# A change to a kernel

A Trainium2 kernel in raw Bass for eight cores. Each change is traced through the code before it is run; then its result is given, and at the end why.

## The inputs

From the reference program:

~~~python
D_MODEL = 2048
BATCH = 16
SEQ = 256
DEPTH = 1
DEC_BATCH = 2
DEC_SEQ = 1024
GRID_W = 64
N_DIR = 2
A_W = D_MODEL // 2
B_W = D_MODEL - A_W
DK_A = 128
DV_A = 128
H_A = A_W // DV_A
DV_B = 256
DK_B = DV_B // 2
H_B = B_W // DV_B
CONV_W = 3
CHUNK = 64
FFN = 4 * D_MODEL
EPS = 1e-6
SPLIT_SIZES = (3 * A_W, A_W, N_DIR * H_A, N_DIR * H_A,
               H_B * DK_B, H_B * DK_B, B_W, B_W, N_DIR * H_B, N_DIR * H_B)
PROJ_W = sum(SPLIT_SIZES)
def setup_inputs(seed: int = 0) -> dict:
    key = jax.random.key(seed)
    ks = jax.random.split(key, 32)
    nrm = jax.random.normal
    d = D_MODEL
    dt = jnp.exp(jax.random.uniform(ks[17], (DEPTH, N_DIR, H_A), minval=np.log(1e-3), maxval=np.log(1e-1)))
    return {
        'x_prompt': nrm(ks[0], (BATCH, SEQ, d), jnp.float32),
        'x_sample': nrm(ks[1], (DEC_BATCH, DEC_SEQ, d), jnp.float32),
        'state_delta': 0.05 * nrm(ks[2], (DEC_BATCH, DEPTH, N_DIR, H_A, DK_A, DV_A), jnp.float32),
        'state_mlstm_C': 0.1 * nrm(ks[3], (DEC_BATCH, DEPTH, N_DIR, H_B, DK_B, DV_B), jnp.float32),
        'state_mlstm_n': 0.1 * nrm(ks[4], (DEC_BATCH, DEPTH, N_DIR, H_B, DK_B), jnp.float32),
        'state_mlstm_m': 0.5 * nrm(ks[5], (DEC_BATCH, DEPTH, N_DIR, H_B), jnp.float32),
        'c': nrm(ks[6], (DEC_BATCH, d), jnp.float32),
        'c_ctx': nrm(ks[7], (d,), jnp.float32),
        'w_ada': 0.5 * d ** -0.5 * nrm(ks[8], (DEPTH, d, 6 * d), jnp.float32),
        'b_ada': 0.01 * nrm(ks[9], (DEPTH, 6 * d), jnp.float32),
        'norm_mix_pre': 1.0 + 0.05 * nrm(ks[10], (DEPTH, d), jnp.float32),
        'norm_mix_post': 1.0 + 0.05 * nrm(ks[11], (DEPTH, d), jnp.float32),
        'norm_ffn_pre': 1.0 + 0.05 * nrm(ks[12], (DEPTH, d), jnp.float32),
        'norm_ffn_post': 1.0 + 0.05 * nrm(ks[13], (DEPTH, d), jnp.float32),
        'w_in': d ** -0.5 * nrm(ks[14], (DEPTH, d, PROJ_W), jnp.float32),
        'conv_w': CONV_W ** -0.5 * nrm(ks[15], (DEPTH, 3 * A_W, CONV_W), jnp.float32),
        'a_log': jnp.log(jax.random.uniform(ks[16], (DEPTH, N_DIR, H_A), minval=1.0, maxval=16.0)),
        'dt_bias': dt + jnp.log(-jnp.expm1(-dt)),
        'norm_a': 1.0 + 0.05 * nrm(ks[18], (DEPTH, DV_A), jnp.float32),
        'mlstm_ibias': -1.0 + 0.1 * nrm(ks[19], (DEPTH, N_DIR, H_B), jnp.float32),
        'mlstm_fbias': jax.random.uniform(ks[20], (DEPTH, N_DIR, H_B), minval=3.0, maxval=6.0),
        'norm_b': 1.0 + 0.05 * nrm(ks[21], (DEPTH, DV_B), jnp.float32),
        'w_out': d ** -0.5 * nrm(ks[22], (DEPTH, d, d), jnp.float32),
        'w_ffn1': d ** -0.5 * nrm(ks[23], (DEPTH, d, FFN), jnp.float32),
        'w_ffn2': FFN ** -0.5 * nrm(ks[24], (DEPTH, FFN, d), jnp.float32),
    }
~~~

## The kernel

This version passes the check below. Parts that the changes do not touch are left out, as marked.

~~~python
import numpy as np
import concourse.bass as bass
import concourse.mybir as mybir
from concourse.bass_utils import run_bass_kernel_spmd
F32 = mybir.dt.float32
BF16 = mybir.dt.bfloat16
F32R = mybir.dt.float32r
AF = mybir.ActivationFunctionType
ALU = mybir.AluOpType
AX = mybir.AxisListType
D = 2048
KC = 16
NT = 1024
NTILE = 8
# ... lines 15 to 24 left out
P_COND, P_BADA, P_NRM, P_CW, P_NAB, P_FLG, P_GP, P_SM, P_MR, NPRM = 0, 16, 112, 176, 248, 251, 253, 301, 309, 312
def make_consts():
# ... lines 27 to 42 left out
    offs, o = {}, 0
    for n in CNAMES:
        offs[n] = (o, c[n].shape[1])
        o += c[n].shape[1]
    return np.ascontiguousarray(np.concatenate([c[n] for n in CNAMES], axis=1)), offs
def fill_of(it):
# ... lines 49 to 66 left out
    if it >= 9:
        g += [(3, 1 + 2 * j, 'f2', ('eb', it - 9, j)) for j in range(4)]
    return sorted(g, key=lambda x: x[0:2])
def count_fill():
    n = {'f0': 0, 'f1': 0, 'f2': 0}
# ... lines 72 to 74 left out
            pos[g] = n[b]
            bank[g] = b
            n[b] += 1
    return pos, bank
# ... lines 79 to 85 stand in the diff
            at = (8 * it + s, 7)
            if g[0] in col and g[2] == 0:
                w.append((('in', col[g[0]] + g[1]), at))
            elif g[0] == 'bq' and g[2] == 0:
                w.append((('in', 32 + g[1]), at))
            elif g[0] == 'bk' and g[2] == 0:
                w.append((('in', 36 + g[1]), at))
            elif g[0] in ('bv0', 'bv1') and g[2] == 0:
                w.append((('in', 40 + 2 * g[1] + int(g[0][2])), at))
            elif g[0] in ('bo0', 'bo1') and g[2] == 0:
                w.append((('in', 48 + 2 * g[1] + int(g[0][2])), at))
# ... lines 97 to 128 left out
def build():
    nc = bass.Bass("TRN2", target_bir_lowering=False)
    cat, offs = make_consts()
    NCF = cat.shape[1]
    def din(name, shape):
        return nc.dram_tensor(name, list(shape), F32, kind="ExternalInput").ap()
    def dout(name, shape):
        return nc.dram_tensor(name, list(shape), F32, kind="ExternalOutput").ap()
    xT = din("xT", [D, NT])
    prm = din("prm", [128, NPRM])
    cst = din("cst", [128, NCF])
# ... lines 140 to 143 left out
    w_gate = din("w_gate", [128, 16 * 48])
# ... lines 145 to 147 left out
    st_m = dout("st_m", [8, 4])
    scr_t = nc.dram_tensor("scr_fm", [32, NT], F32)
    scr = scr_t.ap()
    SEMS = {}
    def sem(name):
        if name not in SEMS:
            SEMS[name] = nc.alloc_semaphore(name=name)
        return SEMS[name]
    def sb(name, shape, dtype):
        return nc.alloc_sbuf_tensor(name, list(shape), dtype)
    scopes = []
    def sbs(name, shape, dtype):
        g = nc.sbuf_tensor(name, list(shape), dtype)
        h = g.__enter__()
        scopes[-1].append(g)
        return h
    def close_scope():
        for g in reversed(scopes.pop()):
            g.__exit__(None, None, None)
    CF = sb("cf", [128, NCF], F32)
    PR = sb("prmt", [128, NPRM], F32)
    ONESB = sb("onesb", [128, 128], BF16)
    IDB = sb("identb", [128, 128], BF16)
    EPSC = sb("epsc", [128, 2], F32)
    WB = [sb("wb%d" % i, [128, 16, 128], BF16) for i in range(NR)]
    yT = sb("yT", [128, KC, NT], BF16)
    modT = sb("modT", [128, 96], F32)
    a1 = sb("a1", [128, KC], F32)
# ... lines 176 to 178 left out
    sT = sb("sT", [128, KC], BF16)
    scopes.append([])
    hT = sbs("hT", [128, KC, NT], BF16)
# ... lines 182 to 184 left out
    EMF = sbs("emf", [128, 32], F32)
    negA = sbs("negA", [128, 16], F32)
    EG = sbs("eg", [128, NTILE, 2, 24], F32)
    DS = sbs("ds", [128, NTILE, 104], F32)
    OSS = sbs("oss", [128, NTILE], F32)
    JNK = sbs("jnk", [128, 2, 256], BF16)
    scopes.append([])
    X = sbs("x", [128, KC, NT], F32)
    SQX = [sbs("sqx%d" % i, [128, NT], BF16) for i in range(2)]
# ... lines 194 to 220 stand in the diff
    STG = [sbs("stg%d" % i, [128, 2, 128], F32) for i in range(2)]
    CIN = [sbs("cin%d" % i, [128, 2, 257], F32) for i in range(2)]
    scopes.append([])
    RAW = [sbs("raw%d" % i, [128, NT], F32) for i in range(2)]
    Y3 = [sbs("ycv%d" % i, [128, NT], F32) for i in range(3)]
    VSB = sbs("vsb", [128, NT], BF16)
# ... lines 227 to 232 stand in the diff
    WT = [sbs("wt%d" % i, [128, 2, 128], BF16) for i in range(2)]
    ATT = [sbs("att%d" % i, [128, 2, 128], BF16) for i in range(3)]
    QG = [sbs("qg%d" % i, [128, 2, 128], BF16) for i in range(3)]
    KD = [sbs("kd%d" % i, [128, 2, 128], BF16) for i in range(3)]
# ... lines 237 to 247 left out
    SD = [sbs("sd%d" % i, [128, 2, 128], F32) for i in range(2)]
# ... lines 249 to 293 left out
    PS = {n: nc.alloc_psum_tensor("ps_" + n, [128, 512], F32)
          for n in ('f0', 'f1', 'f2', 'k', 'i', 'j', 's0', 's1')}
    PSD = [PS['s0'], PS['s1']]
    PDC = [PS['i'], PS['j']]
    def cf(name):
        o, n = offs[name]
        return CF[:, o:o + n]
    def par(c0, n=1):
        return PR[:, c0:c0 + n]
    def wb(i):
        return WB[i % NR]
    def pcol(c0, c1, k):
        return PR[:, c0:c1].unsqueeze(1).to_broadcast([128, k, c1 - c0])
# ... lines 307 to 309 left out
        return t[:, ts[0]::ts[1] - ts[0], :] if ts[1] > ts[0] else t[:, ts[0]::ts[1] - ts[0], :][:, 0:2, :]
    def evacuated(e, g):
        e.wait_ge(sem(FBANK[g] + '_fr'), FPOS[g] + 1)
# ... lines 313 to 330 stand in the diff
        e.memset(EPSC[:, 1:2], 1.0).then_inc(sem('cons'), 1)
        for i in range(ADA1 + NR):
            if i >= NR:
# ... lines 334 to 341 stand in the diff
            if kc % 2 == 0:
                e.wait_ge(sem('sqa'), kc // 2 + 1)
            else:
                e.wait_ge(sem('sqd'), kc // 2 + 1)
            e.matmul(PS['i'][:], ONESB[:], SQX[kc % 2][:, 0:512], start=kc == 0, stop=kc == 15)
            e.matmul(PS['j'][:], ONESB[:], SQX[kc % 2][:, 512:1024], start=kc == 0, stop=kc == 15).then_inc(sem('nx'), 1)
        e.wait_ge(sem('st'), 1)
# ... lines 349 to 399 stand in the diff
        e.activation(sT[:], par(P_COND, 16), AF.Silu).then_inc(sem('st'), 1)
        for kc in range(0, 16, 2):
            if kc % 4 == 0:
                e.wait_ge(sem('x%d' % (kc // 4)), 16)
            if kc >= 2:
                e.wait_ge(sem('nx'), kc - 1)
            e.activation(SQX[0][:], X[:, kc, :], AF.Square).then_inc(sem('sqa'), 1)
        e.wait_ge(sem('nx'), 16)
        e.activation(RVX[:, 0:512], PS['i'][:], AF.Ln, scale=1.0 / D, bias=EPSC[:, 0:1]).then_inc(sem('lnx'), 1)
        e.activation(RVX[:, 512:1024], PS['j'][:], AF.Ln, scale=1.0 / D, bias=EPSC[:, 0:1]).then_inc(sem('lnx'), 1)
# ... lines 410 to 527 stand in the diff
        WAT.setdefault(WL[i - NR][1], []).append(i)
    FILL = {}
    for it in range(-1, 13):
# ... lines 531 to 537 stand in the diff
            if 0 <= m < NA:
                h, (t0, t1) = m // 8, tiles(m)
                if m >= 2:
                    e.wait_ge(sem('ga'), m - 1)
                    e.wait_ge(sem('geb'), m - 1)
                for d, t in ((0, t0), (1, t1)):
                    src = bass.AP(scr_t, (16 * d + 8 + h) * NT + t * 128, [[0, 128], [-8 * NT, 2], [1, 128]])
                    e.dma_start(BC[m % 2][:, d], src).then_inc(sem('bc%d' % (m % 2)), 16)
            if -4 <= n < 60 and n % 8 == 4:
                h = n // 8 + 1
                if h >= 2:
                    for d in range(2):
                        e.wait_ge(sem('sd%d' % d), 16 * (h - 2) + 2)
                e.dma_start(SD[h % 2][:], sdelta[:, h].rearrange("d p n -> p d n")).then_inc(sem('sdl%d' % (h % 2)), 16)
# ... lines 552 to 558 left out
            if 0 <= m < NA and m % 2 == 1:
                h, s, q = m // 8, m % 8, m // 2
                for d in range(2):
                    e.wait_ge(sem('sd%d' % d), 2 * m + 3)
# ... lines 563 to 570 left out
    def pool_mix(e):
        for n in SLOTS:
            it, s = n // 8, n % 8
            h = it + 1
            for u in range(8):
# ... lines 576 to 584 left out
                if 0 <= n < NA and u == 3:
# ... lines 586 to 592 left out
                    idb = cf('ident').unsqueeze(1).to_broadcast([128, 2, 128])
# ... lines 594 to 606 left out
                for i in WAT.get((n, u), []):
                    e.wait_ge(sem(WDONE[i - NR][0]), WDONE[i - NR][1])
                    key = WL[i][0]
                    e.dma_start(wb(i)[:].rearrange("p k n -> p (k n)"), wsrc[key[0]][key[1]]).then_inc(sem('w%d' % (i % NR)), 16)
    def pe_fill(e, n, u):
        it, s = n // 8, n % 8
        if it <= 10:
            for s0, u0, bank, g in fill_of(it):
# ... lines 615 to 629 left out
                elif kind == 'm':
# ... lines 631 to 644 left out
                    ins.then_inc(sem('w_done' if j < 7 else bank + '_ps'), 1)
        for g in FILL.get((n, u), []):
# ... lines 647 to 679 left out
            elif kind == 'btk':
# ... lines 681 to 683 left out
                for i in range(4):
                    t = 4 * half + i
                    ins = e.transpose(PS[bank][:, i * 128:i * 128 + 128], KBF[:, t * 128:t * 128 + 128], cf('ident'))
                ins.then_inc(sem(bank + '_ps'), 1)
            elif kind == 'btv':
                e.wait_ge(sem(bank + '_fr'), FPOS[g])
                evacuated(e, ('bv1', h, 0))
                evacuated(e, ('bv1', h, 1))
                pb = PS[bank][:].bitcast(BF16)
                for t in range(NTILE):
# ... lines 694 to 706 stand in the diff
                    if ci == 0:
                        e.wait_ge(sem('j_ev'), 7 * m + 7)
                    for d in range(2):
                        e.wait_ge(sem('sd%d' % d), c + 1)
                        e.matmul(PSD[d][:, 0:128], WT[m % 2][:, d, :], SAb[d][:], start=True, stop=True
                                 ).then_inc(sem('ws%d' % d), 1)
                if 0 <= m < NA and u % 4 == 2:
# ... lines 714 to 717 left out
                    for d in range(2):
                        po = slice(64 * (ci if d == 0 else 1 - ci), 64 * (ci if d == 0 else 1 - ci) + 64)
# ... lines 720 to 724 left out
                if NA <= m < NU and u % 4 == 1:
# ... lines 726 to 730 left out
                    for d in range(2):
                        ch = ci if d == 0 else 1 - ci
                        po, tk = slice(64 * ch, 64 * ch + 64), slice(ts[d] * 128, ts[d] * 128 + 128)
# ... lines 734 to 793 left out
                if NA <= m < NU and u == 1:
# ... lines 795 to 802 left out
                    for d in range(2):
                        tk = slice(ts[d] * 128, ts[d] * 128 + 128)
# ... lines 805 to 807 left out
    def act_mix(e):
        def evac_wait(g):
            e.wait_ge(sem(FBANK[g] + '_ps'), FPOS[g] + 1)
        for n in SLOTS:
            it, s = n // 8, n % 8
# ... lines 813 to 818 stand in the diff
                                 )._wait_ge(sem('i_mm'), 6 * m + k).then_inc(sem('i_ev'), 1)
                if 0 <= m < NA and k == 7:
                    if m >= 2:
                        for d in range(2):
                            e.wait_ge(sem('vn%d' % d), 2 * (m - 2) + 2)
                    e.activation(UU[m % 2][:], PS['i'][:, 0:256].rearrange("p (d n) -> p d n", d=2), AF.Copy
# ... lines 825 to 870 left out
                if NA <= m < NU and u % 4 == 3:
# ... lines 872 to 874 left out
                    for d in range(2):
                        ch = ci if d == 0 else 1 - ci
                        po = slice(64 * ch, 64 * ch + 64)
                        e.activation(HB[d][po, ts[d], :], PSD[d][po, 0:256], AF.Copy, scale=TM[d][po, 1:2]
                                     )._wait_ge(sem('tm%d' % d), c + 1).then_inc(sem('hb%d' % d), 1)
                if it <= 7 and u == 0 and 1 <= s <= 3 and h <= 7:
# ... lines 881 to 883 left out
                    e.activation(RAW[(3 * h + i) % 2][:, 512:1024], PS[FBANK[g]][:], AF.Copy).then_inc(sem(FBANK[g] + '_fr'), 1)
# ... lines 885 to 892 left out
                if it <= 7 and u == 4 and s <= 2 and h <= 7:
# ... lines 894 to 898 left out
                    e.activation(RAW[(3 * h + i) % 2][:, 0:512], PS[FBANK[g]][:], AF.Copy).then_inc(sem(FBANK[g] + '_fr'), 1)
# ... lines 900 to 911 left out
                for kind, i, at in (('nq', 0, ((4, 7), (5, 0))), ('nk', 1, ((5, 6), (5, 7)))):
                    for half in range(2):
                        if h <= 7 and (s, u) == at[half]:
# ... lines 915 to 922 left out
                            if half == 1:
                                evacuated(e, (kind, h, 0))
                                evacuated(e, (kind, h, 1))
                                e.activation(RVT[:], RVT[:], AF.Exp, scale=-0.5).then_inc(sem('rv'), 1)
# ... lines 927 to 940 left out
                if 1 <= it <= 8 and s == 2 and u == 5:
                    e.activation(OSS[:], OSS[:], AF.Ln, scale=1.0 / 128, bias=EPSC[:, 0:1])._wait_ge(sem('oss'), 10 * (it - 1) + 8
                                                                                                 ).then_inc(sem('oss'), 1)
                    e.activation(OSS[:], OSS[:], AF.Exp, scale=-0.5)._wait_ge(sem('oss'), 10 * (it - 1) + 9).then_inc(sem('oss'), 1)
                if 0 <= b <= 3:
                    if s == 1 and u == 2:
# ... lines 947 to 952 left out
                        e.activation(KBB[b % 2][:], KBF[:], AF.Copy).then_inc(sem('kbb'), 1)
                    for sl, kind in ((1, 'bv0'), (2, 'bv1'), (3, 'bq'), (4, 'bo0'), (5, 'bo1')):
# ... lines 955 to 960 left out
                        ps = PS[FBANK[g]]
                        if kind[0:2] == 'bv':
                            if b >= 1 and kind == 'bv0' and half == 0:
                                e.wait_ge(sem('f1_ps'), FPOS[('btv', b - 1, 1)] + 1)
                            e.activation(VBR[:, int(kind[2]), tk], ps[:], AF.Copy).then_inc(sem(FBANK[g] + '_fr'), 1)
                        elif kind == 'bq':
# ... lines 967 to 969 left out
                            e.activation(QB[b % 2][:, tk], ps[:], AF.Copy, scale=QSC).then_inc(sem(FBANK[g] + '_fr'), 1)
                        else:
                            if b >= 2 and kind == 'bo0' and half == 0:
                                e.wait_ge(sem('f2_fr'), FPOS[('eb', b - 2, 3)] + 1)
                            e.activation(OG[b % 2][:, int(kind[2]), tk], ps[:], AF.Exp, scale=-1.0).then_inc(sem(FBANK[g] + '_fr'), 1)
                    if s == 6 and u == 1:
                        og = OG[b % 2][:].rearrange("p j n -> p (j n)")
                        e.wait_ge(sem('f1_fr'), FPOS[('bo1', b, 1)] + 1)
                        e.activation(og, og, AF.Ln, bias=EPSC[:, 1:2]).then_inc(sem('og0'), 1)
                        e.activation(og, og, AF.Exp, scale=-1.0)._wait_ge(sem('og0'), b + 1).then_inc(sem('og'), 1)
                if 0 <= b - 1 <= 3 and s == 0 and u == 0:
# ... lines 981 to 983 left out
                    e.activation(VE[(b - 1) % 2][:, :, 128:256], src, AF.Copy).then_inc(sem(FBANK[g] + '_fr'), 1)
# ... lines 985 to 991 left out
                if it >= 9 and s == 2 and u == 5:
                    e.activation(OSS[:], OSS[:], AF.Ln, scale=1.0 / 256, bias=EPSC[:, 0:1])._wait_ge(sem('oss'), 10 * (it - 1) + 8
                                                                                                 ).then_inc(sem('oss'), 1)
                    e.activation(OSS[:], OSS[:], AF.Exp, scale=-0.5)._wait_ge(sem('oss'), 10 * (it - 1) + 9).then_inc(sem('oss'), 1)
# ... lines 996 to 1008 stand in the diff
                    q = m // 2
                    for d in range(2):
                        ch = ci if d == 0 else 1 - ci
                        po = slice(64 * ch, 64 * ch + 64)
                        if u % 4 == 1:
                            if ci == 0:
                                e.wait_ge(sem('i_ev'), 6 * m + 6)
                            e.tensor_tensor(VN[d][po, :], UU[m % 2][po, d, :], PSD[d][po, 0:128], ALU.subtract
# ... lines 1017 to 1036 left out
                        e.tensor_copy(OO[d][po, ts[d], :], PSD[d][po, 128:256]).then_inc(sem('sd%d' % d), 1)
# ... lines 1038 to 1043 left out
                if NA <= m < NU and u % 4 == 2:
                    c, bb, ts = 2 * (m - NA) + ci, m // 8 - 8, tiles(m)
                    q = (m - NA) // 2
                    for d in range(2):
                        ch = ci if d == 0 else 1 - ci
                        po = slice(64 * ch, 64 * ch + 64)
# ... lines 1050 to 1059 left out
                        e.reciprocal(TM[d][po, 1:2], TM[d][po, 0:1])._wait_ge(sem('tma%d' % d), 2 * c + 2).then_inc(sem('tm%d' % d), 1)
                        e.scalar_tensor_tensor(CN[d][:], CN[d][:], eg, PDC[d][:, 0:257], ALU.mult, ALU.add).then_inc(sem('cn%d' % d), 1)
                        if c % 4 == 3:
# ... lines 1063 to 1067 left out
                            if c % 16 < 15:
                                e.tensor_scalar(CNb[d][:, 0:257], CN[d][:], par(P_FLG), None, ALU.mult)
                                e.tensor_scalar(CN[d][:], CN[d][:], par(P_FLG), None, ALU.mult).then_inc(sem('cb%d' % d), 1)
# ... lines 1071 to 1083 left out
                if 0 <= m < NA and k <= 6:
                    e.wait_ge(sem('j_mm'), 7 * m + k)
                    ps = PS['j'][:].rearrange("p (a d n) -> p a d n", a=2, d=2)
# ... lines 1087 to 1100 left out
                if 0 <= n < NA:
                    p, hh, ts = n % 2, n // 8, tiles(n)
                    if u == 0:
# ... lines 1104 to 1108 left out
                        e.tensor_tensor(GE[p][:, :, 1:3, :], BC[p][:, :, 1, :].unsqueeze(2).to_broadcast([128, 2, 2, 128]),
                                        MASKS[:, :, 1:3, :], ALU.add).then_inc(sem('ga'), 1)
# ... lines 1111 to 1133 left out
                if h <= 7 and 1 <= s <= 3 and 1 <= u <= 3:
# ... lines 1135 to 1140 left out
                    if u == 1:
                        e.wait_ge(sem('ctr'), 3 * h + i + 1)
                        e.scalar_tensor_tensor(y3[:, :, 1:256], x3[:, :, 0:255], PR[:, P_CW + ci3:P_CW + ci3 + 1], y3[:, :, 1:256],
                                               ALU.mult, ALU.add).then_inc(sem('cv'), 1)
                    elif u == 2:
                        e.scalar_tensor_tensor(y3[:, :, 0:255], x3[:, :, 1:256], PR[:, P_CW + 48 + ci3:P_CW + 49 + ci3], y3[:, :, 0:255],
                                               ALU.mult, ALU.add)._wait_ge(sem('cv'), base + 1).then_inc(sem('cv'), 1)
                    else:
                        e.scalar_tensor_tensor(y4[:, :, 1:4, 0], x4[:, :, 0:3, 63], CWF[:, 0, ci3:ci3 + 1], y4[:, :, 1:4, 0],
                                               ALU.mult, ALU.add)._wait_ge(sem('cv'), base + 2).then_inc(sem('cv'), 1)
                        e.scalar_tensor_tensor(y4[:, :, 0:3, 63], x4[:, :, 1:4, 0], CWF[:, 1, ci3:ci3 + 1], y4[:, :, 0:3, 63],
                                               ALU.mult, ALU.add)._wait_ge(sem('cv'), base + 3).then_inc(sem('conv'), 1)
# ... lines 1153 to 1165 left out
                if (0 <= it <= 6 and s == 7 and u == 7) or (it == 8 and s == 0 and u == 0):
# ... lines 1167 to 1170 left out
                    e.tensor_tensor(modT[:, cl:cl + 8], PS[FBANK[g]][:, 0:8], par(P_BADA + cl, 8), ALU.add).then_inc(sem(FBANK[g] + '_fr'), 1)
# ... lines 1172 to 1257 left out
        e.wait_ge(sem('st_m'), 16)
# ... lines 1259 to 1295 left out
                        ins.then_inc(sem('w_done'), 1)
# ... lines 1297 to 1337 left out
                e.activation(RL[c % 2][:], PS[BK[j]][:], AF.Relu)._wait_ge(sem('w_done'), WDONE[last_block(('w1', c, hf))][1]
                                                                      ).then_inc(sem('e%d' % j), 1)
# ... lines 1340 to 1352 left out
                e.tensor_copy(MIX[:, c, :], PS[BK[j]][:])._wait_ge(sem('w_done'), WDONE[last_block(g)][1]).then_inc(sem('e%d' % j), 1)
# ... lines 1354 to 1371 left out
                e.tensor_copy(FT[:, c, :], PS[BK[j]][:])._wait_ge(sem('w_done'), WDONE[last_block(g)][1]).then_inc(sem('e%d' % j), 1)
# ... lines 1373 to 1459 left out
def kernel(**inputs):
# ... lines 1461 to 1470 left out
    sd = np.zeros((16, 1, 2, 8, 128, 128), f)
# ... lines 1472 to 1487 left out
~~~

## The check

Each version is built for the chip and then run in the instruction-level simulator with its race detector on. The run must end, and the outputs must be finite and agree with the reference within bounds. A version can fail by a data race, a semaphore race, a deadlock, NaN or inf, wrong values, a read of memory that it has not written, or a refusal by the build. The simulator fills memory that was never written with NaN and refuses most reads of bytes that still belong to an earlier tile.

## Change 1, to the kernel above

~~~diff
--- before.py
+++ after.py
@@ -79,7 +79,7 @@
 FPOS, FBANK = count_fill()
 ADA1 = 32
 def weight_order():
-    w = [(('ada', c), (-100, 0)) for c in range(ADA1)]
+    w = [(('ada', c), (-100, 0)) for g in range(4) for c in list(range(4 * g, 4 * g + 4)) + list(range(16 + 4 * g, 20 + 4 * g))]
     col = {'q': 0, 'k': 8, 'v': 16, 'g': 24}
     for it in range(-1, 11):
         for s, u, b, g in fill_of(it):
@@ -194,27 +194,6 @@
     RVX = sbs("rvx", [128, NT], F32)
     close_scope()
     scopes.append([])
-    TZ = sbs("tz", [128, NTILE, 40], F32)
-    TG = sbs("tg", [128, NTILE, 40], F32)
-    GX = sbs("gx", [128, NTILE, 64], F32)
-    LB = sbs("lb", [128, NTILE, 16], F32)
-    CS = sbs("cs", [128, NTILE, 24], F32)
-    TOT = sbs("tot", [128, NTILE, 2, 24], F32)
-    FMF = sbs("fmf", [16, NT], F32)
-    FMB = sbs("fmb", [16, NT], F32)
-    LFT = sbs("lft", [8, NT], F32)
-    LIT = sbs("lit", [8, NT], F32)
-    CUM = sbs("cum", [8, NT], F32)
-    VMX = sbs("vmx", [8, NT], F32)
-    ONE8 = sbs("one8", [8, 256], F32)
-    MX4 = sbs("mx4", [8, 4], F32)
-    MF = sbs("mf", [8, 4], F32)
-    EMS = sbs("ems", [8, 4], F32)
-    XD = sbs("xd", [8, 8, 4], F32)
-    sbs("behind_x", [128, 11 * 1024], F32)
-    GW = sbs("gw", [128, KC, 48], BF16)
-    close_scope()
-    scopes.append([])
     GR = [sbs("graw%d" % i, [128, NT], BF16) for i in range(3)]
     OO = [sbs("oo%d" % i, [128, NTILE, 128], F32) for i in range(2)]
     OS = sbs("osum", [128, NTILE, 128], F32)
@@ -227,6 +206,27 @@
     SQ = sbs("sqb", [128, NT], BF16)
     RVT = sbs("rvt", [128, NT], F32)
     sbs("gap", [128, 64], F32)
+    scopes.append([])
+    TZ = sbs("tz", [128, NTILE, 40], F32)
+    TG = sbs("tg", [128, NTILE, 40], F32)
+    GL = sbs("gl", [128, NTILE, 24], F32)
+    LI = sbs("li", [128, NTILE, 8], F32)
+    LBT = sbs("lbt", [128, NTILE, 2, 8], F32)
+    CS = sbs("cs", [128, NTILE, 24], F32)
+    TOT = sbs("tot", [128, NTILE, 2, 24], F32)
+    TRX = sbs("trx", [128, NTILE, 72], F32)
+    FM = sbs("fm", [32, NT], F32)
+    LFT = sbs("lft", [8, NT], F32)
+    LIT = sbs("lit", [8, NT], F32)
+    CUM = sbs("cum", [8, NT], F32)
+    VMX = sbs("vmx", [8, NT], F32)
+    ONE8 = sbs("one8", [8, 256], F32)
+    MX4 = sbs("mx4", [8, 4], F32)
+    MF = sbs("mf", [8, 4], F32)
+    EMS = sbs("ems", [8, 4], F32)
+    XD = sbs("xd", [8, 8, 4], F32)
+    GW = sbs("gw", [128, KC, 48], BF16)
+    close_scope()
     SA = [sbs("sa%d" % d, [128, 128], F32) for d in range(2)]
     SAb = [sbs("sab%d" % d, [128, 128], BF16) for d in range(2)]
     UU = [sbs("uu%d" % i, [128, 2, 128], F32) for i in range(2)]
@@ -313,18 +313,13 @@
     MO = [offs['maskf'][0], offs['maskb'][0]]
     MASKS = CF[:, MO[0]:MO[0] + 768].rearrange("p (d m n) -> p d m n", d=2, m=3)
     GPS = PS['s0'][:, 0:384].rearrange("p (t n) -> p t n", t=8)
+    ADAB = ['k', 's0', 's1', 'f2']
     def sp_first(e):
         e.dma_start(PR[:], prm).then_inc(sem('prm'), 16)
-        e.dma_start(CF[:], cst).then_inc(sem('cst'), 16)
         for q in range(4):
             e.dma_start(X[:, 4 * q:4 * q + 4, :], xT[512 * q:512 * q + 512, :].rearrange("(k p) n -> p k n", p=128)
                         ).then_inc(sem('x%d' % q), 16)
-        e.wait_ge(sem('fm_d'), 1)
-        e.dma_start(scr[0:16, :], FMF[:]).then_inc(sem('scr'), 16)
-        e.wait_ge(sem('fm_a'), 1)
-        e.dma_start(scr[16:32, :], FMB[:]).then_inc(sem('scr'), 16)
-        e.wait_ge(sem('mf'), 1)
-        e.dma_start(st_m, MF[:]).then_inc(sem('st_m'), 16)
+        e.dma_start(CF[:], cst).then_inc(sem('cst'), 16)
     def pool_first(e):
         e.memset(ONESB[:], 1.0)
         e.memset(EPSC[:, 0:1], EPS)
@@ -334,8 +329,8 @@
                 e.wait_ge(sem(WDONE[i - NR][0]), WDONE[i - NR][1])
             (kind, c), at = WL[i]
             e.dma_start(wb(i)[:].rearrange("p k n -> p (k n)"), wsrc[kind][c]).then_inc(sem('w%d' % (i % NR)), 16)
-        e.wait_ge(sem('ht'), 16)
-        e.dma_start(GW[:].rearrange("p k n -> p (k n)"), w_gate).then_inc(sem('gw'), 16)
+            if i == 24:
+                e.dma_start(GW[:].rearrange("p k n -> p (k n)"), w_gate).then_inc(sem('gw'), 16)
     def pe_first(e):
         e.wait_ge(sem('cons'), 1)
         for kc in range(16):
@@ -349,51 +344,16 @@
         for i in range(ADA1):
             e.wait_ge(sem('w%d' % (i % NR)), 16 * (i // NR + 1))
             for kc in range(16):
-                ins = e.matmul(PS['k'][:, i:i + 1], wb(i)[:, kc, :], sT[:, kc:kc + 1], start=kc == 0, stop=kc == 15)
+                ins = e.matmul(PS[ADAB[i // 8]][:, i % 8:i % 8 + 1], wb(i)[:, kc, :], sT[:, kc:kc + 1], start=kc == 0, stop=kc == 15)
             ins.then_inc(sem('w_done'), 1)
         e.wait_ge(sem('gw'), 16)
-        e.wait_ge(sem('ht'), 16)
+        e.wait_ge(sem('hta'), 8)
+        e.wait_ge(sem('htd'), 8)
         for t in range(NTILE):
             for kc in range(16):
                 ins = e.matmul(PS['s0'][:, t * 48:t * 48 + 48], hT[:, kc, t * 128:t * 128 + 128], GW[:, kc, :],
                                start=kc == 0, stop=kc == 15)
         ins.then_inc(sem('gp'), 1)
-        e.wait_ge(sem('gx'), 1)
-        e.wait_ge(sem('mod1'), 1)
-        for t in range(NTILE):
-            o = t * 24
-            e.matmul(PS['s1'][:, o:o + 8], cf('trif'), GX[:, t, 0:8], start=True, stop=True)
-            e.matmul(PS['s1'][:, o + 8:o + 16], cf('trib'), GX[:, t, 32:40], start=True, stop=True)
-            e.matmul(PS['s1'][:, o + 16:o + 20], cf('trif'), LB[:, t, 0:4], start=True, stop=True)
-            e.matmul(PS['s1'][:, o + 20:o + 24], cf('trib'), LB[:, t, 4:8], start=True, stop=True)
-            for c, on in enumerate(('onesl', 'onesr')):
-                o = t * 48 + c * 24
-                e.matmul(PS['k'][:, o:o + 8], cf(on), GX[:, t, 0:8], start=True, stop=True)
-                e.matmul(PS['k'][:, o + 8:o + 16], cf(on), GX[:, t, 32:40], start=True, stop=True)
-                ins = e.matmul(PS['k'][:, o + 16:o + 24], cf(on), LB[:, t, 0:8], start=True, stop=True)
-        ins.then_inc(sem('g_ct'), 1)
-        e.wait_ge(sem('lnx'), 2)
-        for t in range(NTILE):
-            o = t % 4 * 128
-            pf = PS['i' if t < 4 else 'j']
-            e.matmul(pf[0:16, o:o + 128], GX[:, t, 0:16], cf('trif'), start=True, stop=False)
-            e.matmul(pf[0:16, o:o + 128], GX[:, t, 16:32], cf('ident'), start=False, stop=True)
-            pf = PS['f0' if t < 4 else 'f1']
-            e.matmul(pf[0:16, o:o + 128], GX[:, t, 32:48], cf('trib'), start=True, stop=False)
-            ins = e.matmul(pf[0:16, o:o + 128], GX[:, t, 48:64], cf('ident'), start=False, stop=True)
-        ins.then_inc(sem('g_fm'), 1)
-        for t in range(NTILE):
-            o = t % 4 * 128
-            ins = e.matmul(PS['s0' if t < 4 else 'f2'][0:8, o:o + 128], LB[:, t, 0:8], cf('ident'), start=True, stop=True)
-        ins.then_inc(sem('g_lf'), 1)
-        e.wait_ge(sem('fm_d'), 1)
-        for t in range(NTILE):
-            o = t % 4 * 128
-            ins = e.matmul(PS['i' if t < 4 else 'j'][0:8, o:o + 128], LB[:, t, 8:16], cf('ident'), start=True, stop=True)
-        ins.then_inc(sem('g_li'), 1)
-        e.wait_ge(sem('xd'), 1)
-        e.matmul(PS['k'][:, 0:32], ONE8[:, 0:128], XD[:].rearrange("r a s -> r (a s)"), start=True, stop=True
-                 ).then_inc(sem('g_em'), 1)
     def act_first(e):
         e.wait_ge(sem('prm'), 16)
         e.wait_ge(sem('cons'), 1)
@@ -410,118 +370,168 @@
         e.activation(RVX[:], RVX[:], AF.Exp, scale=-0.5)._wait_ge(sem('lnx'), 2).then_inc(sem('rvx'), 1)
         e.activation(negA[:], par(P_GP, 16), AF.Exp).then_inc(sem('nega'), 1)
         e.activation(EM0[:], par(P_SM, 8), AF.Exp).then_inc(sem('em0'), 1)
-        e.wait_ge(sem('mod1'), 1)
-        for kc in range(16):
-            e.activation(hT[:, kc, :], X[:, kc, :], AF.Identity, scale=a1[:, kc:kc + 1], bias=modT[:, kc:kc + 1]
-                         )._wait_ge(sem('xn'), kc + 1).then_inc(sem('ht'), 1)
-        e.activation(TG[:], TZ[:], AF.Abs)._wait_ge(sem('tz'), 1).then_inc(sem('tg'), 1)
-        e.activation(TG[:], TG[:], AF.Exp, scale=-1.0)._wait_ge(sem('tg'), 1).then_inc(sem('tg'), 1)
-        e.activation(TG[:], TG[:], AF.Ln, bias=EPSC[:, 1:2])._wait_ge(sem('tg'), 2).then_inc(sem('tg'), 1)
-        e.wait_ge(sem('g_fm'), 1)
-        e.activation(FMB[:, 0:512], PS['f0'][0:16, :], AF.Copy)
-        e.activation(FMB[:, 512:1024], PS['f1'][0:16, :], AF.Copy).then_inc(sem('fm_a'), 1)
-        e.wait_ge(sem('cs'), 1)
-        e.activation(EG[:].rearrange("p t c n -> p (t c n)"), TOT[:].rearrange("p t c n -> p (t c n)"), AF.Exp)
-        e.activation(DS[:, :, 32:40], GX[:, :, 24:32], AF.Exp)
-        e.activation(DS[:, :, 40:48], GX[:, :, 56:64], AF.Exp)
-        e.activation(DS[:, :, 88:96], CS[:, :, 16:24], AF.Exp, scale=-1.0)
-        e.wait_ge(sem('ds'), 1)
-        e.activation(DS[:, :, 48:64], DS[:, :, 16:32], AF.Exp)
-        e.activation(DS[:, :, 64:88], DS[:, :, 64:88], AF.Exp)
-        e.activation(DS[:, :, 96:104], DS[:, :, 96:104], AF.Exp).then_inc(sem('dse'), 1)
-        e.wait_ge(sem('mf'), 1)
-        e.activation(EMS[:], MF[:], AF.Exp, scale=-1.0).then_inc(sem('ems'), 1)
+        for g in range(4):
+            e.wait_ge(sem('mod1'), g + 1)
+            for kc in (4 * g, 4 * g + 2):
+                e.wait_ge(sem('xn'), kc + 1)
+                e.activation(hT[:, kc, :], X[:, kc, :], AF.Identity, scale=a1[:, kc:kc + 1], bias=modT[:, kc:kc + 1]
+                             ).then_inc(sem('hta'), 1)
     def dve_first(e):
         e.wait_ge(sem('prm'), 16)
         e.tensor_scalar(NFL[:], par(P_FLG), -1.0, None, ALU.mult).then_inc(sem('nfl'), 1)
         e.tensor_scalar(CWF[:, 0, :], par(P_CW, 24), NFL[:, 0:1], None, ALU.mult)._wait_ge(sem('nfl'), 1)
         e.tensor_scalar(CWF[:, 1, :], par(P_CW + 48, 24), NFL[:, 0:1], None, ALU.mult)
-        e.wait_ge(sem('cst'), 16)
-        e.tensor_copy(IDB[:], cf('ident')).then_inc(sem('idb'), 1)
         for kc in range(1, 16, 2):
             if kc % 4 == 1:
                 e.wait_ge(sem('x%d' % (kc // 4)), 16)
             if kc >= 2:
                 e.wait_ge(sem('nx'), kc - 1)
             e.tensor_tensor(SQX[1][:], X[:, kc, :], X[:, kc, :], ALU.mult).then_inc(sem('sqd'), 1)
+        e.wait_ge(sem('cst'), 16)
+        e.tensor_copy(IDB[:], cf('ident')).then_inc(sem('idb'), 1)
+        e.wait_ge(sem('nega'), 1)
+        e.tensor_scalar(negA[:], negA[:], -1.0, None, ALU.mult).then_inc(sem('nega2'), 1)
         e.wait_ge(sem('rvx'), 1)
         for kc in range(16):
-            e.tensor_tensor(X[:, kc, :], X[:, kc, :], RVX[:], ALU.mult).then_inc(sem('xn'), 1)
-        e.wait_ge(sem('w_done'), ADA1)
-        e.tensor_tensor(modT[:, 0:32], PS['k'][:, 0:32], par(P_BADA, 32), ALU.add).then_inc(sem('mod0'), 1)
-        e.scalar_tensor_tensor(a1[:], modT[:, 16:32], 1.0, par(P_NRM, 16), ALU.add, ALU.mult
-                               )._wait_ge(sem('mod0'), 1).then_inc(sem('mod1'), 1)
-        e.wait_ge(sem('nega'), 1)
-        e.tensor_scalar(negA[:], negA[:], -1.0, None, ALU.mult).then_inc(sem('nega2'), 1)
-        e.wait_ge(sem('ht'), 16)
-        e.memset(GX[:], 0.0).then_inc(sem('gx0'), 1)
-        e.memset(ONE8[:], 1.0).then_inc(sem('one8'), 1)
-        e.wait_ge(sem('gp'), 1)
-        e.tensor_tensor(TZ[:, :, 0:16], GPS[:, :, 0:16], pcol(P_GP + 16, P_GP + 32, 8), ALU.add)
-        e.tensor_scalar(TZ[:, :, 16:32], GPS[:, :, 16:32], -1.0, None, ALU.mult)
-        e.tensor_tensor(LB[:, :, 8:16], GPS[:, :, 32:40], pcol(P_GP + 32, P_GP + 40, 8), ALU.add)
-        e.scalar_tensor_tensor(TZ[:, :, 32:40], GPS[:, :, 40:48], -1.0, pcol(P_GP + 40, P_GP + 48, 8),
-                               ALU.mult, ALU.subtract).then_inc(sem('tz'), 1)
-        e.wait_ge(sem('tg'), 3)
-        e.scalar_tensor_tensor(TG[:], TZ[:], 0.0, TG[:], ALU.max, ALU.add)._wait_ge(sem('tz'), 1).then_inc(sem('sp'), 1)
-        e.wait_ge(sem('gx0'), 1)
-        e.wait_ge(sem('nega2'), 1)
-        e.wait_ge(sem('sp'), 1)
-        nf = negA[:, 0:8].unsqueeze(1).to_broadcast([128, 8, 8])
-        nb = negA[:, 8:16].unsqueeze(1).to_broadcast([128, 8, 8])
-        for o in (0, 8):
-            e.tensor_tensor(GX[:, :, o:o + 8], TG[:, :, 0:8], nf, ALU.mult)
-            e.tensor_tensor(GX[:, :, 32 + o:40 + o], TG[:, :, 8:16], nb, ALU.mult)
-        e.tensor_scalar(GX[:, :, 24:32], TG[:, :, 16:24], -1.0, None, ALU.mult)
-        e.tensor_scalar(GX[:, :, 56:64], TG[:, :, 24:32], -1.0, None, ALU.mult)
-        e.tensor_scalar(LB[:, :, 0:8], TG[:, :, 32:40], -1.0, None, ALU.mult).then_inc(sem('gx'), 1)
-        e.wait_ge(sem('g_ct'), 1)
-        e.tensor_copy(CS[:].rearrange("p t n -> p (t n)"), PS['s1'][:, 0:192])
-        e.tensor_copy(TOT[:].rearrange("p t c n -> p (t c n)"), PS['k'][:, 0:384]).then_inc(sem('cs'), 1)
-        e.wait_ge(sem('cs'), 1)
-        e.tensor_scalar(DS[:, :, 0:16], CS[:, :, 0:16], -1.0, None, ALU.mult)
-        e.wait_ge(sem('gx'), 1)
-        e.tensor_tensor(DS[:, :, 16:24], CS[:, :, 0:8], GX[:, :, 24:32], ALU.add)
-        e.tensor_tensor(DS[:, :, 24:32], CS[:, :, 8:16], GX[:, :, 56:64], ALU.add)
-        e.tensor_tensor(DS[:, :, 80:88], LB[:, :, 8:16], CS[:, :, 16:24], ALU.subtract).then_inc(sem('ds0'), 1)
-        e.wait_ge(sem('ds0'), 1)
-        for c in range(2):
-            po = slice(64 * c, 64 * c + 64)
-            e.tensor_tensor(DS[po, :, 64:80], TOT[po, :, c, 0:16], CS[po, :, 0:16], ALU.subtract)
-            ins = e.tensor_tensor(DS[po, :, 96:104], DS[po, :, 80:88], TOT[po, :, c, 16:24], ALU.add)
-        ins.then_inc(sem('ds'), 1)
-        e.wait_ge(sem('g_fm'), 1)
-        e.tensor_copy(FMF[:, 0:512], PS['i'][0:16, :])
-        e.tensor_copy(FMF[:, 512:1024], PS['j'][0:16, :]).then_inc(sem('fm_d'), 1)
-        e.wait_ge(sem('g_lf'), 1)
-        e.tensor_copy(LFT[:, 0:512], PS['s0'][0:8, :])
-        e.tensor_copy(LFT[:, 512:1024], PS['f2'][0:8, :]).then_inc(sem('lft'), 1)
-        e.wait_ge(sem('g_li'), 1)
-        e.tensor_copy(LIT[:, 0:512], PS['i'][0:8, :])
-        e.tensor_copy(LIT[:, 512:1024], PS['j'][0:8, :]).then_inc(sem('lit'), 1)
-        e.wait_ge(sem('lft'), 1)
-        e.wait_ge(sem('one8'), 1)
-        for q in range(4):
-            k = slice(256 * q, 256 * q + 256)
-            ins = e.tensor_tensor_scan(CUM[:, k], ONE8[:], LFT[:, k], 0.0, ALU.mult, ALU.add)
-        ins.then_inc(sem('cum'), 1)
-        e.wait_ge(sem('lit'), 1)
-        e.wait_ge(sem('cum'), 1)
-        e.scalar_tensor_tensor(VMX[:], CUM[:], PR[0:8, P_MR:P_MR + 1], LIT[:], ALU.mult, ALU.add).then_inc(sem('vmx'), 1)
-        e.scalar_tensor_tensor(VMX[:], LFT[:], PR[0:8, P_MR + 1:P_MR + 2], VMX[:], ALU.mult, ALU.add
-                               )._wait_ge(sem('vmx'), 1).then_inc(sem('vmx'), 1)
-        e.tensor_reduce(MX4[:], VMX[:].rearrange("r (s t) -> r s t", s=4), AX.X, ALU.max
-                        )._wait_ge(sem('vmx'), 2).then_inc(sem('vmx'), 1)
-        e.wait_ge(sem('vmx'), 3)
-        e.scalar_tensor_tensor(MF[:], CUM[:, 255::256], PR[0:8, P_MR + 2:P_MR + 3], MX4[:], ALU.mult, ALU.add
-                               ).then_inc(sem('vmx'), 1)
-        e.tensor_tensor(MF[:], MF[:], CUM[:, 255::256], ALU.max)._wait_ge(sem('vmx'), 4).then_inc(sem('mf'), 1)
-        e.wait_ge(sem('ems'), 1)
-        for q in range(4):
-            ins = e.tensor_scalar(XD[:, :, q], CF[0:8, offs['ident'][0]:offs['ident'][0] + 8], EMS[:, q:q + 1], None, ALU.mult)
-        ins.then_inc(sem('xd'), 1)
-        e.wait_ge(sem('g_em'), 1)
-        e.tensor_copy(EMF[:], PS['k'][:, 0:32]).then_inc(sem('emf'), 1)
+            ins = e.tensor_tensor(X[:, kc, :], X[:, kc, :], RVX[:], ALU.mult).then_inc(sem('xn'), 1)
+        for g in range(4):
+            q, ps = 4 * g, PS[ADAB[g]]
+            e.wait_ge(sem('w_done'), 8 * g + 8)
+            e.tensor_tensor(modT[:, q:q + 4], ps[:, 0:4], par(P_BADA + q, 4), ALU.add)
+            e.tensor_tensor(modT[:, 16 + q:20 + q], ps[:, 4:8], par(P_BADA + 16 + q, 4), ALU.add).then_inc(sem('mod0'), 1)
+            e.scalar_tensor_tensor(a1[:, q:q + 4], modT[:, 16 + q:20 + q], 1.0, par(P_NRM + q, 4), ALU.add, ALU.mult
+                                   )._wait_ge(sem('mod0'), g + 1).then_inc(sem('mod1'), 1)
+            e.wait_ge(sem('mod1'), g + 1)
+            e.wait_ge(sem('xn'), 16)
+            for kc in (q + 1, q + 3):
+                e.tensor_scalar(hT[:, kc, :], X[:, kc, :], a1[:, kc:kc + 1], modT[:, kc:kc + 1], ALU.mult, ALU.add
+                                ).then_inc(sem('htd'), 1)
+    def sp_gates(e):
+        e.wait_ge(sem('fm'), 2)
+        e.dma_start(scr, FM[:]).then_inc(sem('scr'), 16)
+        e.wait_ge(sem('mf'), 1)
+        e.dma_start(st_m, MF[:]).then_inc(sem('st_m'), 16)
+    def pe_gates(e, n, u):
+        if (n, u) == (-8, 5):
+            e.wait_ge(sem('gx'), 1)
+            e.wait_ge(sem('cst'), 16)
+            gl = GL[:].rearrange("p t n -> p (t n)")
+            e.matmul(PS['s1'][:, 0:192], cf('trif'), gl, start=True, stop=True)
+            e.matmul(PS['s1'][:, 192:384], cf('trib'), gl, start=True, stop=True)
+            e.matmul(PS['k'][:, 0:192], cf('onesl'), gl, start=True, stop=True)
+            e.matmul(PS['k'][:, 192:384], cf('onesr'), gl, start=True, stop=True).then_inc(sem('g_ct'), 1)
+        if (n, u) == (-7, 1):
+            e.wait_ge(sem('trx'), 1)
+            e.wait_ge(sem('lnx'), 2)
+            for t in range(NTILE):
+                o = t % 4 * 128
+                ins = e.transpose(PS['i' if t < 4 else 'j'][0:72, o:o + 128], TRX[:, t, :], cf('ident'))
+            ins.then_inc(sem('g_tr'), 1)
+        if (n, u) == (-5, 0):
+            e.wait_ge(sem('xd'), 1)
+            e.matmul(PS['k'][:, 0:32], ONE8[:, 0:128], XD[:].rearrange("r a s -> r (a s)"), start=True, stop=True
+                     ).then_inc(sem('g_em'), 1)
+    def act_gates(e, n, u):
+        if (n, u) == (-8, 1):
+            e.activation(TG[:], TZ[:], AF.Abs)._wait_ge(sem('tz'), 1).then_inc(sem('tg'), 1)
+            e.activation(TG[:], TG[:], AF.Exp, scale=-1.0)._wait_ge(sem('tg'), 1).then_inc(sem('tg'), 1)
+            e.activation(TG[:], TG[:], AF.Ln, bias=EPSC[:, 1:2])._wait_ge(sem('tg'), 2).then_inc(sem('tg'), 1)
+        if (n, u) == (-7, 2):
+            e.wait_ge(sem('g_tr'), 1)
+            e.activation(FM[:, 0:512], PS['i'][0:32, :], AF.Copy).then_inc(sem('fm'), 1)
+            e.activation(FM[:, 512:1024], PS['j'][0:32, :], AF.Copy).then_inc(sem('fm'), 1)
+            e.wait_ge(sem('ds'), 1)
+            e.activation(EG[:].rearrange("p t c n -> p (t c n)"), TOT[:].rearrange("p t c n -> p (t c n)"), AF.Exp)
+            e.activation(DS[:, :, 32:48], LBT[:].rearrange("p t d n -> p t (d n)"), AF.Exp)
+            e.activation(DS[:, :, 88:96], CS[:, :, 16:24], AF.Exp, scale=-1.0)
+            e.activation(DS[:, :, 48:64], DS[:, :, 16:32], AF.Exp)
+            e.activation(DS[:, :, 64:88], DS[:, :, 64:88], AF.Exp)
+            e.activation(DS[:, :, 96:104], DS[:, :, 96:104], AF.Exp).then_inc(sem('dse'), 1)
+        if (n, u) == (-6, 2):
+            e.wait_ge(sem('mf'), 1)
+            e.activation(EMS[:], MF[:], AF.Exp, scale=-1.0).then_inc(sem('ems'), 1)
+    def dve_gates(e, n, u):
+        if (n, u) == (-8, 0):
+            e.memset(TRX[:], 0.0).then_inc(sem('trx0'), 1)
+            e.memset(ONE8[:], 1.0).then_inc(sem('one8'), 1)
+            e.wait_ge(sem('gp'), 1)
+            e.tensor_tensor(TZ[:, :, 0:16], GPS[:, :, 0:16], pcol(P_GP + 16, P_GP + 32, 8), ALU.add)
+            e.tensor_scalar(TZ[:, :, 16:32], GPS[:, :, 16:32], -1.0, None, ALU.mult)
+            e.tensor_tensor(LI[:], GPS[:, :, 32:40], pcol(P_GP + 32, P_GP + 40, 8), ALU.add).then_inc(sem('li'), 1)
+            e.scalar_tensor_tensor(TZ[:, :, 32:40], GPS[:, :, 40:48], -1.0, pcol(P_GP + 40, P_GP + 48, 8),
+                                   ALU.mult, ALU.subtract).then_inc(sem('tz'), 1)
+        if (n, u) == (-8, 3):
+            e.wait_ge(sem('tg'), 3)
+            e.scalar_tensor_tensor(TG[:], TZ[:], 0.0, TG[:], ALU.max, ALU.add)._wait_ge(sem('tz'), 1).then_inc(sem('sp'), 1)
+            e.wait_ge(sem('nega2'), 1)
+            e.wait_ge(sem('sp'), 1)
+            e.tensor_tensor(GL[:, :, 0:16], TG[:, :, 0:16], negA[:].unsqueeze(1).to_broadcast([128, 8, 16]), ALU.mult)
+            e.tensor_scalar(GL[:, :, 16:24], TG[:, :, 32:40], -1.0, None, ALU.mult).then_inc(sem('gx'), 1)
+            e.tensor_scalar(LBT[:].rearrange("p t d n -> p t (d n)"), TG[:, :, 16:32], -1.0, None, ALU.mult).then_inc(sem('gx'), 1)
+        if (n, u) == (-8, 6):
+            e.wait_ge(sem('g_ct'), 1)
+            fw = PS['s1'][:, 0:192].rearrange("p (t n) -> p t n", t=8)
+            bw = PS['s1'][:, 192:384].rearrange("p (t n) -> p t n", t=8)
+            e.tensor_copy(CS[:, :, 0:8], fw[:, :, 0:8])
+            e.tensor_copy(CS[:, :, 8:16], bw[:, :, 8:16])
+            e.tensor_copy(CS[:, :, 16:20], fw[:, :, 16:20])
+            e.tensor_copy(CS[:, :, 20:24], bw[:, :, 20:24]).then_inc(sem('cs'), 1)
+            for c in range(2):
+                ins = e.tensor_copy(TOT[:, :, c, :], PS['k'][:, 192 * c:192 * c + 192].rearrange("p (t n) -> p t n", t=8))
+            ins.then_inc(sem('cs'), 1)
+            tr4 = TRX[:, :, 0:32].rearrange("p t (d a n) -> p t d a n", d=2, a=2)
+            cs3 = CS[:, :, 0:16].rearrange("p t (d n) -> p t d n", d=2)
+            e.wait_ge(sem('trx0'), 1)
+            e.wait_ge(sem('gx'), 2)
+            e.tensor_copy(TRX[:, :, 32:40], GL[:, :, 16:24])
+            e.wait_ge(sem('li'), 1)
+            e.tensor_copy(TRX[:, :, 64:72], LI[:])
+            e.wait_ge(sem('cs'), 1)
+            e.tensor_copy(tr4[:, :, :, 0, :], cs3)
+            e.tensor_tensor(tr4[:, :, :, 1, :], cs3, LBT[:], ALU.add).then_inc(sem('trx'), 1)
+            e.tensor_scalar(DS[:, :, 0:16], CS[:, :, 0:16], -1.0, None, ALU.mult)
+            e.tensor_tensor(DS[:, :, 16:32], CS[:, :, 0:16], LBT[:].rearrange("p t d n -> p t (d n)"), ALU.add)
+            e.tensor_tensor(DS[:, :, 80:88], LI[:], CS[:, :, 16:24], ALU.subtract).then_inc(sem('ds0'), 1)
+            e.wait_ge(sem('ds0'), 1)
+            e.wait_ge(sem('cs'), 2)
+            for c in range(2):
+                po = slice(64 * c, 64 * c + 64)
+                e.tensor_tensor(DS[po, :, 64:80], TOT[po, :, c, 0:16], CS[po, :, 0:16], ALU.subtract)
+                ins = e.tensor_tensor(DS[po, :, 96:104], DS[po, :, 80:88], TOT[po, :, c, 16:24], ALU.add)
+            ins.then_inc(sem('ds'), 1)
+        if (n, u) == (-7, 4):
+            e.wait_ge(sem('g_tr'), 1)
+            for q in range(2):
+                k = slice(512 * q, 512 * q + 512)
+                e.tensor_copy(LFT[:, k], PS['ij'[q]][32:40, :])
+                ins = e.tensor_copy(LIT[:, k], PS['ij'[q]][64:72, :])
+            ins.then_inc(sem('lit'), 1)
+            e.wait_ge(sem('lit'), 1)
+            e.wait_ge(sem('one8'), 1)
+            for q in range(4):
+                k = slice(256 * q, 256 * q + 256)
+                ins = e.tensor_tensor_scan(CUM[:, k], ONE8[:], LFT[:, k], 0.0, ALU.mult, ALU.add)
+            ins.then_inc(sem('cum'), 1)
+        if (n, u) == (-7, 7):
+            e.wait_ge(sem('cum'), 1)
+            e.scalar_tensor_tensor(VMX[:], CUM[:], PR[0:8, P_MR:P_MR + 1], LIT[:], ALU.mult, ALU.add).then_inc(sem('vmx'), 1)
+            e.scalar_tensor_tensor(VMX[:], LFT[:], PR[0:8, P_MR + 1:P_MR + 2], VMX[:], ALU.mult, ALU.add
+                                   )._wait_ge(sem('vmx'), 1).then_inc(sem('vmx'), 1)
+        if (n, u) == (-6, 0):
+            e.tensor_reduce(MX4[:], VMX[:].rearrange("r (s t) -> r s t", s=4), AX.X, ALU.max
+                            )._wait_ge(sem('vmx'), 2).then_inc(sem('vmx'), 1)
+            e.wait_ge(sem('vmx'), 3)
+            e.scalar_tensor_tensor(MF[:], CUM[:, 255::256], PR[0:8, P_MR + 2:P_MR + 3], MX4[:], ALU.mult, ALU.add
+                                   ).then_inc(sem('vmx'), 1)
+            e.tensor_tensor(MF[:], MF[:], CUM[:, 255::256], ALU.max)._wait_ge(sem('vmx'), 4).then_inc(sem('mf'), 1)
+        if (n, u) == (-6, 4):
+            e.wait_ge(sem('ems'), 1)
+            for q in range(4):
+                ins = e.tensor_scalar(XD[:, :, q], CF[0:8, offs['ident'][0]:offs['ident'][0] + 8], EMS[:, q:q + 1], None, ALU.mult)
+            ins.then_inc(sem('xd'), 1)
+        if (n, u) == (-5, 4):
+            e.wait_ge(sem('g_em'), 1)
+            e.tensor_copy(EMF[:], PS['k'][:, 0:32]).then_inc(sem('emf'), 1)
     SLOTS = range(-8, 102)
     WAT = {}
     for i in range(ADA1 + NR, len(WL)):
@@ -531,7 +541,8 @@
         for s, u, b, g in fill_of(it):
             FILL.setdefault((8 * it + s, u), []).append(g)
     def sp_mix(e):
-        e.wait_ge(sem('scr'), 32)
+        sp_gates(e)
+        e.wait_ge(sem('scr'), 16)
         e.wait_ge(sem('dse'), 1)
         for n in SLOTS:
             m = n + 1
@@ -694,13 +705,16 @@
                     ins = e.transpose(pb[:, t * 128:t * 128 + 128], VBR[:, half, t * 128:t * 128 + 128], IDB[:])
                 ins.then_inc(sem(bank + '_ps'), 1)
     def pe_mix(e):
-        e.wait_ge(sem('emf'), 1)
         e.wait_ge(sem('idb'), 1)
-        e.wait_ge(sem('dse'), 1)
-        e.wait_ge(sem('scr'), 32)
-        e.wait_ge(sem('st_m'), 16)
+        e.wait_ge(sem('mod1'), 4)
         for n in SLOTS:
+            if n == -2:
+                e.wait_ge(sem('emf'), 1)
+                e.wait_ge(sem('dse'), 1)
+                e.wait_ge(sem('scr'), 16)
+                e.wait_ge(sem('st_m'), 16)
             for u in range(8):
+                pe_gates(e, n, u)
                 m, ci = n - 2, u // 4
                 if 0 <= m < NA and u % 4 == 0:
                     c = 2 * m + ci
@@ -813,6 +827,7 @@
             h = it + 1
             b = it - 7
             for u in range(8):
+                act_gates(e, n, u)
                 m, k = n - 1, u + 1
                 if 0 <= m < NA and k <= 5:
                     e.activation(CHQ[k % 2][:].bitcast(F32R), PS['i'][:, 0:256].rearrange("p (d n) -> p d n", d=2), AF.Copy
@@ -996,13 +1011,15 @@
     def dve_mix(e):
         def evac_wait(g):
             e.wait_ge(sem(FBANK[g] + '_ps'), FPOS[g] + 1)
-        e.wait_ge(sem('sdl0'), 16)
-        for d in range(2):
-            e.tensor_copy(SAb[d][:], SD[0][:, d, :]).then_inc(sem('sd%d' % d), 1)
         for n in SLOTS:
             it, s = n // 8, n % 8
             h, b = it + 1, it - 7
             for u in range(8):
+                dve_gates(e, n, u)
+                if (n, u) == (0, 0):
+                    e.wait_ge(sem('sdl0'), 16)
+                    for d in range(2):
+                        e.tensor_copy(SAb[d][:], SD[0][:, d, :]).then_inc(sem('sd%d' % d), 1)
                 m, ci = n - 2, u // 4
                 if 0 <= m < NA and u % 4 in (1, 3):
                     c, hh, ts = 2 * m + ci, m // 8, tiles(m)
~~~

### Trace

1. Hunks in diff order.
- `weight_order`: the 32 `ada` entries are reordered as four groups of (4 shift, 4 scale) chunks.
- Scopes: the gate scratch leaves its own scope. It is re-opened inside the mixer scope, after `gap`, and closed before `SA`. New names are `GL`, `LI`, `LBT`, `TRX`, `FM`. `behind_x` is gone.
- `ADAB` = banks k, s0, s1, f2.
- `sp_first`: `cst` is loaded last; the scr and st_m stores move to `sp_gates`.
- `pool_first`: the `GW` load moves to i == 24, without the `ht` wait.
- `pe_first`: ada columns go over four banks; `ht` is replaced by `hta`/`htd`; the gate matmuls leave.
- `act_first` and `dve_first`: hT is split, even kc on ScalarE (`hta`), odd kc on VectorE (`htd`). `mod1` counts to 4.
- `*_gates`: the gate chain is spread over slots -8 to -5.
- `sp_mix`, `pe_mix`, `act_mix`, `dve_mix`: they call the gates; scr is now 16; start waits move to n == -2 and (0,0).

2. Ada order. For g = 0, positions 0..7 hold chunks 0,1,2,3,16,17,18,19. `PS[ADAB[i // 8]][:, i % 8:...]` puts them in bank k, columns 0..7. VectorE waits `w_done` 8 and adds columns 0:4 to `P_BADA + 0` and 4:8 to `P_BADA + 16`. For g = 3, positions 24..31 hold chunks 12..15 and 28..31, in bank f2, with `w_done` 32. Indices agree. All 32 entries carry the same `at`.

3. Do PE and VectorE meet in an ada bank? While VectorE reads k, PE fills s0, a different bank. The gate-projection matmul reuses s0 behind `hta` 8 and `htd` 8. The eighth `htd` follows the group-3 `mod1`, and VectorE's read of s0 lies earlier in that chain. `pe_mix` waits `mod1` 4 before the fills can use f2. These banks are ordered.

4. Space and overlay. Lines 194 to 236 are all printed, so offsets can be formed from the byte where `X` starts, the place where the mixer scope also starts (both follow `JNK`, and X's scope is closed first). X scope: X 65536, SQX 2 x 2048, RVX 4096, end 73728.
Mixer scope: GR 6144; OO to 14336; OS to 18432; STG to 20480; CIN (2 x 2056) to 24592; RAW to 32784; Y3 to 45072; VSB to 47120; SQ to 49168; RVT to 53264; gap to 53520.
Gates: TZ to 54800; TG 56080; GL 56848; LI 57104; LBT 57616; CS 58384; TOT 59920; TRX 62224; FM 66320; LFT 70416; LIT 74512; CUM 78608; VMX 82704; ONE8 83728; the small ones to about 83904; GW after that. Allocator padding of CIN or the small tiles would shift this by tens of bytes only.

5. Is the early `GW` load at i == 24 safe while X is live? GW begins near 83904, past 73728, so it touches neither X nor RVX. The source is fp32 and the tile bf16; the cast is issued from GpSimd, which the Trainium skill's DMA page names as the path for casts. PE waits `gw` 16. Closed by position.

6. Which gate tiles lie on X? Each X chunk is 4096 bytes: chunk 13 is 53248..57344, chunk 14 is 57344..61440, chunk 15 is 61440..65536. TZ through LI (nearly all) lie on chunk 13, TRX on 14 and 15, FM on 15, SQX and RVX. Each first write must come after the last read of the X bytes beneath it, and the reads are now split between ScalarE and VectorE.

7. First gate writes. VectorE at (-8,0):
`e.memset(TRX[:], 0.0).then_inc(sem('trx0'), 1)`
`e.memset(ONE8[:], 1.0)`
`e.wait_ge(sem('gp'), 1)`
TZ, LI and everything later come after `gp`. PE raises `gp` only after `hta` 8 and `htd` 8, so those are ordered behind all X reads. ONE8 at 82704 is beyond X. The TRX memset, however, stands in front of the `gp` wait.

8. Is the TRX memset ordered behind ScalarE's read of X chunk 14? TRX covers 59920..62224, so 59920..61440 is chunk 14 (its last 380 columns) on all 128 partitions. Chunk 14 is even: ScalarE reads it in group 3, `for kc in (4 * g, 4 * g + 2)` = 12, 14, after `mod1` 4, and raises `hta`. VectorE raises `mod1` to 4 itself, waits `mod1` 4 and `xn` 16, does kc 13 and 15, then leaves `dve_first`. The printed head of `dve_mix` has no wait left: `sdl0` moved to (0,0), and `dve_gates` runs first inside u == 0. Nothing printed on VectorE waits for `hta`. The removed code had `e.wait_ge(sem('ht'), 16)` immediately before `e.memset(GX[:], 0.0)`; that wait left with the block. The lines that call `dve_first` and `dve_mix` are not shown.

9. Can an earlier wait cover it by implication? VectorE's waits of that stretch are `rvx`, `w_done` 32, `mod0`, `mod1` and `xn`; `w_done` comes from the ada matmuls, which do not depend on hT. None follows ScalarE's chunk 14. In time, both engines start from the same `mod1`. ScalarE takes about 1 us per 1024 columns and chunk 14 is its second, while VectorE's two fp32-source ops can be about half that each. The memset can therefore land while chunk 14 is still being read. The accesses are unordered under any schedule, and hT chunk 14 could take zeros. VectorE's own chunk 15 read precedes the memset in its queue, but no wait stands between them.

10. Remaining places. The fp32 transposes write i and j partitions 0..71. ScalarE then reads 0:32 while VectorE reads 32:40 and 64:72: other quadrants of the same bank, which the PSUM page of the Trainium skill allows. The forward and backward cumulative sums in s1 (0:192, 192:384) and the totals in k fit one 2 KiB bank each. `FM` is read by SP after `fm` 2. `XD` is ready before PE at (-5,0), and `emf` precedes n == -2. `LBT` has its own second `gx`, awaited as 2 on VectorE; ScalarE reaches it through `ds`. No cycle shows: VectorE (-8,3) needs ScalarE (-8,1), PE (-8,5) needs VectorE (-8,3), and SP's `mf` comes from VectorE (-6,0).

11. Do tiles such as `SAb` overwrite live gate data? `SAb` is written at (0,0), far behind the VectorE gates. SP's `SD` load follows `scr` 16 and `dse`. The placement of tiles in lines 237 to 247 is left out, so nothing further is claimed there.

12. Ranking. The one fault found is the memset of `TRX` over X chunk 14, unordered with ScalarE's read of it, present on every schedule and met before any output is compared. The race detector should report it first; altered hT values would be only its consequence. The forecast is a data race.

Verdict before the run: it fails with a data race (chance of passing: 7 in 100).

### Result

The version read memory that it had not written, or went out of bounds.

~~~text
RuntimeError: Attempt to read data for sbuf tensor x (id: 33) accessed memory that's potentially conflicting with
  - trx (line 161, 
~~~

## Trying a fix

Step 8 found this. The message, cut after "line 161,", has a read of `x` meeting `trx`: the `TRX` memset over chunks 14 and 15. The repair must hold that memset for `hta` 8 and `htd` 8; these waits restore what `ht` 16 gave, and leave it ahead of `gp`.

~~~diff
--- before.py
+++ after.py
@@ -453,4 +453,6 @@
     def dve_gates(e, n, u):
         if (n, u) == (-8, 0):
+            e.wait_ge(sem('hta'), 8)
+            e.wait_ge(sem('htd'), 8)
             e.memset(TRX[:], 0.0).then_inc(sem('trx0'), 1)
             e.memset(ONE8[:], 1.0).then_inc(sem('one8'), 1)
~~~

All sixteen reads of `X` that form `hT` now finish before `TRX` is written. Each semaphore reaches exactly 8, and neither engine needs `trx0` to get there, so no cycle arises. Other printed gate writes already follow `gp`. The remaining risk is a second fault hidden behind this one: tiles in left-out lines lie on the gate scratch, and Pool or SP may first write one before its last gate use. Passing is more likely than not. Chance of passing: 72 in 100.

The patched version passed the check.

The run confirms the two waits together; neither was tested alone, and no chip ran the patched version. They cure the fault. The wait on `htd`, raised by VectorE itself, covers VectorE's own read of chunk 15. Given up is the memset's overlap with ScalarE's last `X` reads. "Other printed gate writes already follow `gp`" is false: the `ONE8` memset and the `GW` load precede it, both beyond `X`. The risk from left-out tiles was a guess.

## Why change 1 failed

The deciding rule is that a tile reusing bytes may be written only after every engine's last access to the old tile on those bytes; here the access left unordered is a read. It comes from the byte overlap between the two `sbs` tiles, and from the engines running independently.

In the passing kernel `e.wait_ge(sem('ht'), 16)` stood before `e.memset(GX[:], 0.0)`, so all 16 reads had ended. A chip could be harmed too: the Trainium skill's overview calls unsynchronised access to one memory a real hazard, and ScalarE could read zeros in place of `X`, which would leave only the shift from `modT` in that part of hT (not run).

The trace in hindsight. Step 12 forecast the wrong kind of failure. It says "The race detector should report it first", assuming that an unordered overlap between two engines is always reported as a data race. The printed check says the simulator "refuses most reads of bytes that still belong to an earlier tile". X and TRX are two tiles on the same bytes, and step 9 itself said that the memset can land while chunk 14 is still being read. Those facts made a refused read at least as likely as a race report before the run.

Step 9 says that hT chunk 14 could take zeros. The zeros would be the input: the activation has `bias=modT[:, kc:kc + 1]`, so those columns of hT would take the shift alone.

Step 6 has slips. `FM` spans 62224..66320 and SQX spans 65536..69632, so FM reaches chunk 15 and SQX but not RVX; it is `LFT` (66320..70416) and `LIT` (70416..74512) that reach RVX. The step also left out `LBT`, `CS` and `TOT`, which lie wholly or partly on chunk 14. They are written only after `gp`, so the finding stands. No second fault was named, and the patched version's pass showed none.

To carry over. When a change lays new tiles over an old tile's bytes or splits its uses over more engines, check that the first write of each new tile is ordered after every engine's last access to the bytes beneath it, by a wait or an explicit drain, of its own or an earlier one. If the overlap lies between two different tiles, expect that this simulator may refuse the read as another tile's data before reporting a race.
